# A change to a kernel

A Trainium2 kernel in Tile. Each change is traced through the code before it is run; then its result is given, and at the end why.

## The inputs

From the reference program:

~~~python
D_MODEL = 1024
BATCH = 1
SEQ = 512
DEPTH = 1
CHUNK = 64
EPS = 1e-6
POOL_WINDOWS = (2, 4, 8, 16)
POOL_WIDTH = D_MODEL
POOL_GROUP = POOL_WIDTH // len(POOL_WINDOWS)
LRU_WIDTH = D_MODEL
LRU_BLOCKS = 16
LRU_BLOCK = LRU_WIDTH // LRU_BLOCKS
CONV_WIDTH = 4
LRU_C = 8.0
SB_HEADS = 8
SB_HEAD_DIM = 128
SB_WIDTH = SB_HEADS * SB_HEAD_DIM
Q_BLOCK = 128
N_BRANCH = 3
IN_COLS = POOL_WIDTH + LRU_WIDTH + 3 * SB_WIDTH + N_BRANCH * D_MODEL
D_FF = ((8 * D_MODEL + 3 * 256 - 1) // (3 * 256)) * 256
kernel_name = "hybrid_pool_rglru_stickbreak_block"
_drawn_inputs = setup_inputs
def setup_inputs(seed: int = 0) -> dict:
    key = jax.random.key(seed)
    ks = jax.random.split(key, 24)
    f32 = jnp.float32
    nrm = lambda k, shape, s: jax.random.normal(k, shape, f32) * s
    u = jax.random.uniform(ks[13], (DEPTH, LRU_WIDTH), f32, minval=0.9, maxval=0.999)
    p = u ** (1.0 / LRU_C)
    lru_lambda = jnp.log(p) - jnp.log1p(-p)
    return {
        "x": nrm(ks[0], (BATCH, SEQ, D_MODEL), 1.0),
        "norm_mix": 1.0 + nrm(ks[1], (DEPTH, D_MODEL), 0.02),
        "w_in": nrm(ks[2], (DEPTH, D_MODEL, IN_COLS), D_MODEL ** -0.5),
        "b_gate": nrm(ks[3], (DEPTH, N_BRANCH * D_MODEL), 0.01),
        "w_pool": nrm(ks[4], (DEPTH, len(POOL_WINDOWS), POOL_GROUP, POOL_GROUP), POOL_GROUP ** -0.5),
        "pool_scale": 1.0 + nrm(ks[5], (DEPTH, POOL_WIDTH), 0.1),
        "conv_w": nrm(ks[6], (DEPTH, CONV_WIDTH, LRU_WIDTH), CONV_WIDTH ** -0.5),
        "conv_b": nrm(ks[7], (DEPTH, LRU_WIDTH), 0.01),
        "w_rg": nrm(ks[8], (DEPTH, LRU_BLOCKS, LRU_BLOCK, LRU_BLOCK), LRU_BLOCK ** -0.5),
        "b_rg": nrm(ks[9], (DEPTH, LRU_WIDTH), 0.01),
        "w_ig": nrm(ks[10], (DEPTH, LRU_BLOCKS, LRU_BLOCK, LRU_BLOCK), LRU_BLOCK ** -0.5),
        "b_ig": nrm(ks[11], (DEPTH, LRU_WIDTH), 0.01),
        "lru_lambda": lru_lambda,
        "q_norm": 1.0 + nrm(ks[14], (DEPTH, SB_HEAD_DIM), 0.02),
        "k_norm": 1.0 + nrm(ks[15], (DEPTH, SB_HEAD_DIM), 0.02),
        "w_branch": nrm(ks[16], (DEPTH, N_BRANCH, D_MODEL, D_MODEL), D_MODEL ** -0.5),
        "w_out": nrm(ks[17], (DEPTH, D_MODEL, D_MODEL), D_MODEL ** -0.5),
        "norm_ffn": 1.0 + nrm(ks[18], (DEPTH, D_MODEL), 0.02),
        "w_ffn_gate": nrm(ks[19], (DEPTH, D_MODEL, D_FF), D_MODEL ** -0.5),
        "w_ffn_up": nrm(ks[20], (DEPTH, D_MODEL, D_FF), D_MODEL ** -0.5),
        "w_ffn_down": nrm(ks[21], (DEPTH, D_FF, D_MODEL), D_FF ** -0.5),
    }
def setup_inputs(seed=0):
    import zlib
    import numpy as np
    out = dict(_drawn_inputs(seed))
    spreads = {}
    factors = {'norm_mix': 3.849,
     'b_gate': 8.0,
     'b_rg': 56.405,
     'b_ig': 48.043,
     'q_norm': 8.0,
     'k_norm': 8.0,
     'norm_ffn': 4.571,
     'conv_b': 6.204}
    for name, (base, spread) in spreads.items():
        noise = np.random.default_rng([zlib.crc32(name.encode()), seed]).standard_normal(out[name].shape)
        drawn = base * np.exp(spread * noise) if base else spread * noise
        out[name] = __import__('jax').numpy.asarray(drawn.astype(out[name].dtype))
    for name, factor in factors.items():
        out[name] = (out[name] * factor).astype(out[name].dtype)
    return out
~~~

## The kernel

This version passes the check below. Parts that the changes do not touch are left out, as marked.

~~~python
from contextlib import ExitStack, nullcontext
import concourse.bass as bass
import concourse.tile as tile
from concourse import mybir
from concourse.masks import make_identity
from concourse._compat import with_exitstack
F32 = mybir.dt.float32
F32R = mybir.dt.float32r
BF16 = mybir.dt.bfloat16
AF = mybir.ActivationFunctionType
ALU = mybir.AluOpType
AX = mybir.AxisListType
# ... lines 13 to 15 left out
D = 1024
KT = D // P
# ... lines 18 to 21 left out
HD = 128
# ... lines 23 to 30 left out
H = S // 2
# ... lines 32 to 53 left out
def layer_kernel(ctx: ExitStack, tc: tile.TileContext, x, xt, vecs, w_in, w_qkv7, w_gate7, w_pool, w_rg, w_ig,
# ... lines 55 to 103 left out
    def split_w(raw, shape, n):
# ... lines 105 to 109 left out
        with tc.high_priority(60):
            act(hi, raw, AF.Copy)
            los.append(dve.tensor_tensor(lo, raw, hi.bitcast(F32), ALU.subtract).ins)
        return hi, lo
    def add_direct(key, src, a, b):
        def make(n):
            raw = wp.tile([P, a, b], F32, tag="raw", name="raw" + n)
            raws.append(nc.sync.dma_start(raw, src).ins)
            return split_w(raw, [P, a, b], n)
        specs.append((key, make))
    def add_chunk256(key, ap, c0):
        add_direct(key + (0,), cols(ap, 0, 4, c0, 256), 4, 256)
        add_direct(key + (1,), cols(ap, 4, 4, c0, 256), 4, 256)
# ... lines 123 to 153 left out
    def add_seven(un, nm, i):
        u, pieces, shape = UNITS[un]
        last = i == pieces - 1
        def make(n):
# ... lines 158 to 166 left out
            if last:
                if un < 3:
                    seven_load(un + 1, {"S1": ("21",), "S3": ("11",), "S4": ("12",), "22": ("22",)}.get(nm, ()))
                elif un == 3 and nm == "11":
                    with tc.issue_after(add.ins):
                        seven_load(un + 1, ("21", "11"))
                elif un == 3:
                    seven_load(un + 1, {"12": ("12",), "S2": ("22",)}.get(nm, ()))
            return parts
        specs.append((("seven", u, nm, i), make))
    def add_then(f):
        specs[-1] = (specs[-1][0], lambda n, make=specs[-1][1]: (make(n), f())[0])
    for n in range(4):
        add_direct(("first", n), cols(w_in, 2 * n, 2, 5120, 512), 2, 512)
    for c in range(2, 4):
        add_gate(0, c)
    for n in (0, 1, 2, 4, 3, 5, 6, 7):
        if n < 4:
            add_lru(n)
        else:
            add_gate(1, n - 4)
    add_then(lambda: seven_load(0, ("21", "11", "12", "22")))
    for n, (u, pieces, _) in enumerate(UNITS):
        for nm in ORDER:
            for i in range(pieces):
                add_seven(n, nm, i)
    for c in POOL:
        add_pool(c)
    for br in BRANCHES[:2]:
        for c in range(4):
            add_branch(br, c)
    BORDER = ((0, "11"), (0, "S1"), (1, "S1"), (0, "S2"), (0, "12"), (0, "S3"), (1, "11"),
              (0, "S4"), (1, "S2"), (0, "22"), (1, "12"), (1, "S4"), (1, "S3"), (1, "22"))
    BY, BX = {}, {}
    BNEXT = {"11": ("21", BY), "S1": ("11", BX), "S2": ("12", BX)}
    def bsrc(u, nm):
        return w_br7[u, CH[nm], KH[nm]]
    def add_branch7(u, nm):
        def make(n):
            if nm in ("12", "22"):
                t = wp.tile([P, 2, 4, P], F32, tag="raw", name="raw" + n)
                nc.sync.dma_start(t, bsrc(u, nm))
            else:
                t = (BY if nm in ("11", "S3") else BX)[u]
            parts = split_w(t, [P, 2, 4, P], n)
            if nm in BNEXT:
                m, buf = BNEXT[nm]
                nc.gpsimd.dma_start(buf[u], bsrc(u, m), accum_op=ALU.add)
            return parts
        specs.append((("b7", u, nm), make))
    for u, nm in BORDER:
        add_branch7(u, nm)
    for c, half in ((0, 0), (1, 0), (0, 1), (1, 1), (2, 0), (2, 1), (3, 0), (3, 1)):
        add_direct(("out", c, half), cols(w_out, 4 * half, 4, c * 256, 256), 4, 256)
    for c in range(NDIRECT):
        add_chunk256(("fg", c), w_fg, c * 256)
        add_chunk256(("fu", c), w_fu, c * 256)
    n_before_down = len(specs)
    for e in range(2):
        add_direct(("fd", e), cols(w_fd, 0, 2, e * 512, 512), 2, 512)
    ready = {}
    state = {"i": 1, "stop": n_before_down, "many": True}
    def emit_next():
        i = state["i"]
        if i >= len(specs):
            return
        state["i"] = i + 1
        key, make = specs[i]
        with tc.high_priority((320 if key[:2] == ("seven", 2) else AHEAD) if i > 6 else 0):
            ready[key] = make(str(i))
    def weights(*key):
        while key not in ready:
            emit_next()
        while len(ready) < 3 and state["i"] < state["stop"]:
            emit_next()
        return ready.pop(key)
    def mm3(ps, lh, ll, rh, rl, start, stop, skip=False, b=H):
# ... lines 244 to 250 stand in the diff
            for k in range(4):
                for n, (a, b) in enumerate(((0, 0), (0, 1), (1, 0))):
                    nc.tensor.matmul(o, a_[a][:, w, k, :], il2(b_[b][:, k, :]),
                                     start=first and n == k == 0,
                                     stop=last and n == 2 and k == 3, skip_group_check=True)
    vt = cst.tile([P, NV], F32, tag="vt", name="vt")
    def vcol(name, i=0):
        o = VOFF[name] + i
        return vt[:, o:o + 1]
    warm = cst.tile([P, P], BF16, tag="warm", name="warm")
    dve.memset(warm, 1.0)
    idn = cst.tile([P, P], F32, tag="idn", name="idn")
    make_identity(nc, idn)
    ones = cst.tile([P, P], F32, tag="ones", name="ones")
    nc.gpsimd.memset(ones, 1.0)
    mhalf = cst.tile([P, 32], F32, tag="mhalf", name="mhalf")
    nc.gpsimd.memset(mhalf, -0.5)
    def rsqrt(y, ms, n, sfx, t=None, eng=dve):
        if t is None:
            t = cst.tile([P] + list(n), F32, tag="rsq" + sfx[0], name="rsq" + sfx, bufs=2)
        e = mhalf[:, 0:n[0]] if len(n) == 1 else mhalf[:, 0:8].rearrange("p (a b) -> p a b", a=2)
        nc.gpsimd.tensor_tensor(t, ms, e, ALU.pow)
        eng.tensor_tensor(y, t, t, ALU.mult)
        eng.tensor_tensor(y, y, ms, ALU.mult)
        eng.tensor_scalar(y, y, -0.5, 1.5, ALU.mult, ALU.add)
        eng.tensor_tensor(y, y, t, ALU.mult)
    merged = []
    pairs = []
    bg = []
    abg = []
    def nothing():
        pass
    def tick(n=1):
        for _ in range(n):
            if abg:
                abg.pop(0)()
            for _ in range(1 + (len(bg) > 8 and "many" in state)):
                if bg:
                    bg.pop(0)()
    def half_chunk(pss, key, half, rhs, nticks, lo_last=False):
        wh, wl = weights(*key, half)
        if lo_last:
            for lo in range(2):
                for j in range(2):
                    for k in range(4 * half, 4 * half + 4):
                        for w, r in (((wl, 0),) if lo else ((wh, 0), (wh, 1))):
                            nc.tensor.matmul(pss[j], w[:, k % 4, j * P:(j + 1) * P], il(rhs[k][r]),
                                             start=k == 0 and not lo and r == 0,
                                             stop=k == KT - 1 and bool(lo))
            return
        if key == ("br", BRANCHES[0], 0):
            for j in range(2):
                cs = slice(j * P, (j + 1) * P)
                for r in range(2):
                    for k in range(4 * half, 4 * half + 4):
                        for w in ((wh,) if r else (wh, wl)):
                            nc.tensor.matmul(pss[j], w[:, k % 4, cs], il(rhs[k][r]),
                                             start=k == r == 0 and w is wh,
                                             stop=k == KT - 1 and r == 1)
                tick(nticks)
            return
        for j in range(2):
# ... lines 313 to 320 stand in the diff
        if pool is None:
            return [pmm.tile([P, S], F32, tag="mm", name=nm + f"_{j}") for j in range(2)]
        t = pool.tile([P, 2, S], F32, tag="mm", name=nm)
        return t if pair else [t[:, j, :] for j in range(2)]
    def chan_chunk(key, rhs, nticks=0, pool=None, pair=False):
        pss = chunk_psum(key, pool, pair)
        for half in range(2):
            half_chunk(pss if type(pss) is list else [pss[:, j, :] for j in range(2)], key, half, rhs,
                       nticks)
        return pss
    def merge(br, c, pss, gts):
        for j in range(2):
            if br == BRANCHES[0]:
                if j == 0:
                    pair = mp.tile([P, 2, S], F32, tag="m", name=f"m{c}")
                    pairs.append(pair)
                m = pair[:, j, :]
                dve.scalar_tensor_tensor(two(m), two(gts[j]), 1.0, in_order(pss[j]), ALU.add, ALU.mult)
                merged.append(m)
            else:
                m = merged[2 * c + j]
                dve.scalar_tensor_tensor(two(gts[j]), two(gts[j]), 1.0, in_order(pss[j]), ALU.add, ALU.mult)
                dve.tensor_tensor(m, m, gts[j], ALU.add)
    qd = {(t, i): dr.tile([S, 512], F32, tag=f"qd{t}{i}", name=f"qd{t}{i}")
          for t in range(3) for i in range(2)}
    gd = {(br, c): dr.tile([2 * P, S], F32, tag=f"gd{br}{c}", name=f"gd{br}{c}")
          for br in range(2) for c in range(4)}
    gd2 = {(cc, j): dr.tile([P, 2, S], F32, tag=f"gd2{cc}{j}", name=f"gd2{cc}{j}")
           for cc in range(2) for j in range(2)}
    yd = [[dr.tile([P, 4, S], F32R, tag=f"yd{p_}{i}", name=f"yd{p_}{i}") for i in range(2)]
          for p_ in "hl"]
    HH = [hp.tile([P, 4, S], F32R, tag=f"HH{i}", name=f"HH{i}") for i in range(2)]
    HL = [hp.tile([P, 4, S], F32R, tag=f"HL{i}", name=f"HL{i}") for i in range(2)]
    hn = [(HH[k // 4][:, k % 4, :], HL[k // 4][:, k % 4, :]) for k in range(KT)]
    qrs = cst.tile([P, 2, 4, 8], F32, tag="qrs", name="qrs")
    qss = cst.tile([P, 4, 8], F32, tag="qss", name="qss")
    invpos = cst.tile([P, 16], F32, tag="invpos", name="invpos")
    qg = cst.tile([P, 1], F32, tag="qg", name="qg")
    cpos = cst.tile([P, 8], F32, tag="cpos", name="cpos")
    cneg = cst.tile([P, 8], F32, tag="cneg", name="cneg")
    bhalf = cst.tile([P, 16], F32, tag="bhalf", name="bhalf")
    brg = cst.tile([P, 8], F32, tag="brg", name="brg")
    with ExitStack() as first:
        ap0 = first.enter_context(tc.tile_pool(name="ap0", bufs=1))
        pools["ap0"] = ap0
        pb = first.enter_context(tc.tile_pool(name="pb", bufs=4, space=PSUM))
        def w4(shape, name, dt=F32):
            return b4(shape, name, "w", dt)
        def t4(shape, name, dt=F32):
            return b4(shape, name, "t", dt)
        wps = pb.tile([P, 2, S], F32, tag="mm", name="warm_ps")
        for i in range(WARM):
            nc.tensor.matmul(wps[:, 0, :], warm, warm.unsqueeze(1).to_broadcast([P, 4, P]), start=True, stop=True)
        xp = [w4([2, S], f"xt{n}") for n in range(4)]
        xts = [xp[k // 2][:, k % 2, :] for k in range(KT)]
        hu = []
        def load_xt(k):
            nc.sync.dma_start(xts[k], xt[k * P:(k + 1) * P, :])
        def make_h(k):
            t = t4([2, S], f"hu{k}", F32R)
            hh, hl = t[:, 0, :], t[:, 1, :]
            gcol = vcol("norm_mix", k)
            act(hh, xts[k], AF.Copy, scale=gcol)
            dve.scalar_tensor_tensor(hl, xts[k], gcol, hh.bitcast(F32), ALU.mult, ALU.subtract)
            hu.append((hh, hl))
        hi0, lo0 = (t.rearrange("p (a b) -> p a b", a=2) for t in weight_tiles("whi0", "wlo0"))
        raw0 = wp.tile([P, 2, 512], F32, tag="raw", name="raw0")
        ready["first", 0] = hi0, lo0
        src0 = cols(w_in, 0, 2, 5120, 512)
        nc.sync.dma_start(vt, vecs)
        for k in range(2):
            load_xt(k)
            (nc.sync if k else nc.scalar).dma_start(raw0[:, k, :], src0[:, k, :])
            dve.tensor_copy(hi0[:, k, :], raw0[:, k, :])
# ... lines 395 to 404 left out
        for k in range(5, KT):
# ... lines 406 to 424 left out
        def rms_broadcast():
            ps = pb.tile([P, 2, S], F32, tag="mm", name="rbps")[:, 0, :]
# ... lines 427 to 437 left out
        def norm_h(n):
            t = xp[n]
            for kk in range(2):
                k = 2 * n + kk
                dve.scalar_tensor_tensor(t[:, kk, :], xts[k], vcol("norm_mix", k), rb,
# ... lines 443 to 490 left out
        def gate_store(br, c, pss, scaled):
            gt = b4([2, S], f"gt{br}{c}")
            for j in range(2):
                o = two(gt[:, j, :])
                g = in_order(pss[j])
# ... lines 496 to 518 left out
        def lru_chunk(c):
# ... lines 520 to 533 left out
            def split():
                st["h"], st["l"] = b4([2, S], f"xch{c}", "b", F32R), b4([2, S], f"xcl{c}", "b", F32R)
                dve.tensor_copy(st["h"], xc)
                st["lo"] = dve.tensor_tensor(st["l"], xc, st["h"].bitcast(F32), ALU.subtract).ins
                st["r"], st["i"] = b4([2, S], f"lr{c}"), b4([2, S], f"li{c}")
            def gates():
                ps = [pb.tile([P, 2, S], F32, tag="mm", name=f"lg{c}{j}") for j in range(2)]
# ... lines 541 to 567 left out
        def behind_lo(c):
            return tc.issue_after(lru[c]["lo"])
        def lru_exp(cs):
            for c in cs:
# ... lines 572 to 575 left out
            for c in cs:
# ... lines 577 to 601 left out
        pss = [chunk_psum(("gate", 0, c), pb) for c in range(2)]
        for k in range(KT):
            if k % 2 == 0:
                wh, wl = weights("first", k // 2)
            for w, x_ in ((wh, 0), (wl, 0), (wh, 1)):
                for n in range(4):
                    nc.tensor.matmul(pss[n // 2][n % 2], w[:, k % 2, n * P:(n + 1) * P], il(hu[k][x_]),
                                     start=k == 0 and w is wh and x_ == 0,
                                     stop=k == KT - 1 and x_ == 1)
            if k == 3:
                input_rms()
        bg.append(rms_broadcast)
        bg.extend([lambda n=n: norm_h(n) for n in range(4)])
        bg[2:2] = [lambda: gate_store(0, 0, pss[0], False)]
        bg[4:4] = [lambda: gate_store(0, 1, pss[1], False)]
        pss.append(chan_chunk(("gate", 0, 2), hu, 2, pb))
        bg.append(lambda: gate_store(0, 2, pss[2], False))
        bg.extend([lru_constants, load_lru_weights])
        pss.append(chan_chunk(("gate", 0, 3), hu, 2, pb))
        gate_store(0, 3, pss[3], False)
        tick(len(bg))
        def gate1(c):
            gate_store(1, c, chan_chunk(("gate", 1, c), hn, 1, pb), True)
        def step(*fs):
            bg.append(lambda: [f() for f in fs])
# ... lines 627 to 646 left out
        bg.extend(prepare_t())
# ... lines 648 to 652 left out
        def post(t, i, j, r):
# ... lines 654 to 659 left out
            for a in range(2):
                for n in range(4):
                    cs = slice(n * HD, (n + 1) * HD)
                    act(z[:, a, cs], r[:, a, cs], AF.Square, accum_out=sums[:, a, n:n + 1])
            if t == 0 and i > j:
                state["last"] = lambda: turn(t, i, j, r, z)
# ... lines 666 to 670 left out
            bg.append(lambda: post2(t, i, j, r, z, sums))
# ... lines 672 to 688 left out
        def tok_product(t, nm, ps, first):
            bh, bl = BQ[WITH[nm]]
            for i in range(2):
                ah, al = weights("seven", t, nm, i)
                tick()
                for a in range(2):
                    ts_ = slice(a * P, (a + 1) * P)
                    for kk in range(2):
                        k = 2 * i + kk
                        for n, (b_, a_) in enumerate(((bh, ah), (bh, al), (bl, ah))):
                            nc.tensor.matmul(ps[:, a, :], b_[:, k, ts_], il(a_[:, kk, :]),
                                             start=first and n == k == 0, stop=n == 2 and k == 3,
                                             skip_group_check=True)
                    tick()
        for t in VKQ:
            ps = {}
            r = {}
            def snap(key, src):
                r[key] = b4([2, 512], f"r{t}{key[0]}{key[1]}")
                with tc.high_priority(EARLY):
                    state["snap"] = act(two(r[key]), in_order(src), AF.Copy, scale=-1.0 if key[0] else 1.0)
            def post_behind(key):
                with tc.issue_after(state["snap"].ins):
                    post(t, *key, r[key])
            def final(key, src):
                v = two(r[key])
                dve.tensor_tensor(v, v, in_order(src), ALU.subtract if key[0] else ALU.add)
                if (t, key) == (0, (1, 0)):
                    state["last"] = lambda v=r[key]: post(0, 1, 0, v)
                elif (t, key) != (0, (0, 0)):
                    bg.append(lambda t=t, key=key, v=r[key]: post(t, *key, v))
            def bank(nm):
                ps[nm] = pb.tile([P, 2, 512], F32, tag="mm", name=f"ps_q{t}{nm}")
                return ps[nm]
            for nm in ORDER:
# ... lines 724 to 744 left out
                if (t, nm) == (VKQ[0], "S3"):
                    def last_scan():
                        for j in range(2):
                            with tc.issue_after(los[j - 5]):
# ... lines 749 to 758 left out
        for cc in range(2):
            tx, ty = (b4([2, S], f"g{n}{cc}", "bw"[cc]) for n in "xy")
            if cc:
                dve.memset(pb.tile([P, 2, S], F32, tag="mm", name="skip_g")[:, 0, 0:1], 0.0)
            Y = pb.tile([P, 2, S], F32, tag="mm", name=f"ps_gy{cc}")
            X = pb.tile([P, 2, S], F32, tag="mm", name=f"ps_gx{cc}")
# ... lines 765 to 772 left out
            for nm in ORDER:
# ... lines 774 to 782 left out
                if (cc, nm) == (0, "S4"):
                    state["last"]()
                if (cc, nm) == (1, "S1"):
                    with tc.issue_after(los[-1]):
                        state["last"]()
                if (cc, nm) == (1, "12"):
                    q_scales()
        while bg:
# ... lines 791 to 806 left out
    with ExitStack() as mix:
# ... lines 808 to 852 left out
        def pool_back(g, j):
            wh, wl = pool_w[g]
            hl = pool_p[g]
            ps = paux.tile([P, S], F32, tag="aux", name=f"pps{g}{j}")
            for kk in range(2):
                cs = slice(j * P, (j + 1) * P)
                mm3(ps, wh[:, kk, cs], wl[:, kk, cs], hl[kk][0], hl[kk][1], kk == 0, kk == 1)
# ... lines 860 to 865 left out
        def queue_pool_back(g):
            for j in range(2):
                bg.append(lambda j=j: pool_back(g, j))
            if g == POOL[1]:
                bg.append(lambda: load_pool_weights(1))
        def pool_chunk(g):
            pss = chan_chunk(("pool", g), hn, 1)
            us = [evac_u(pss[j], f"up{g}{j}", g == POOL[3]) for j in range(2)]
# ... lines 874 to 878 left out
            bg.extend([lambda: mean(0), lambda: mean(1)])
            if g != POOL[0]:
                queue_pool_back(POOL[POOL.index(g) - 1])
                back = bg[-3 if POOL.index(g) == 2 else -2]
                bg[bg.index(back)] = lambda: (back(), split.pop(0)())
            else:
                bg.append(lambda: split.pop(0)())
# ... lines 886 to 890 left out
        def branch(br, c, rhs):
            with tc.issue_after(raws[-1]) if (br, c) == (1, 2) else nullcontext():
# ... lines 893 to 897 left out
        def head_tasks(h):
# ... lines 899 to 939 left out
            def scores(a):
# ... lines 941 to 943 left out
                for i in ZORDER[a]:
# ... lines 945 to 949 left out
                    mm3(z[:, c0:c0 + n], qh[:, ii], ql[:, ii], kh[:, 0:n], kl[:, 0:n], True, True, b=64)
# ... lines 951 to 954 left out
                for i in ZORDER[a]:
                    _, c0, n = ZSEG[i]
                    cs = slice(c0, c0 + n)
                    zs, Ki, Ai = z[:, cs], K[:, cs], A[:, cs]
# ... lines 959 to 968 left out
            def wtrans():
# ... lines 970 to 984 left out
                state["wtl", h] = lo.ins
            def yout():
                ps = paux.tile([P, S], F32, tag="aux", name=f"py{h}")
                vh, vl = st["v"]
                for k in range(3):
                    t, c0, q0 = WTSEG[k]
                    ws = slice(c0, c0 + (4 - q0) * P)
                    mm3(ps[:, q0 * P:], vh[:, k, :], vl[:, k, :], wth[t][:, ws], wtl[t][:, ws],
# ... lines 993 to 1022 left out
        def third_part(n):
            y, b = ysb[n + 4], ysb[n][:, H:S]
            hl = [slot_ld(f"B34{p_}{n}", (2, H), F32R) for p_ in "hl"]
            with tc.issue_after(state["wtl", min(n + 5, 7)]):
# ... lines 1027 to 1073 left out
        tick(max(len(bg), len(abg)))
        del state["many"]
    pmms.close()
    fp = ctx.enter_context(tc.tile_pool(name="fp", bufs=4, space=PSUM, reuse_waits="tile"))
    for n in range(2):
        nc.vector.memset(fp.tile([P, 2, S], F32, tag="mm", name=f"skip{n}")[:, 0, 0:1], 0.0)
    mt = [None] * KT
    with ExitStack() as third:
        ap2 = third.enter_context(tc.tile_pool(name="ap2", bufs=4, reuse_waits="tile"))
        bg.extend([lambda n=n: third_part(n) for n in range(4)] + [lambda n=n: fourth_part(n) for n in range(4)])
# ... lines 1084 to 1116 left out
        for u, nm in BORDER:
            z, half, first_, sn, ts_ = plan[nm]
            if (u, z) not in bank:
                bank[u, z] = fp.tile([P, 2, S], F32, tag="mm", name=f"ps_b{z}{u}")
# ... lines 1121 to 1123 left out
            for w in range(2):
                o = ps[:, w, half * H:(half + 1) * H]
                for k in range(4):
                    for n, (x_, y_) in enumerate(((0, 0), (0, 1), (1, 0))):
                        nc.tensor.matmul(o, ah[x_][:, w, k, :], il2(b[k][y_]), start=first_ and n == k == 0,
                                         stop=n == 2 and k == 3, skip_group_check=True)
            if sn is not None:
                if (u, sn) not in snaps:
                    snaps[u, sn] = ap2.tile([P, 2, S], F32, tag="t", name=f"bt{u}{sn}")
                with tc.high_priority(EARLY):
                    act(two2(snaps[u, sn][:, :, ts_]), in_order2(ps[:, :, hi]), AF.Copy,
                        scale=-1.0 if sn and (u, sn) in gated else 1.0)
            if nm in ("S2", "S3") and (u, sn) in gated:
                gate7(u, sn)
            tick()
            if nm == "S4":
                merge7(u, 0, ps)
            if nm == "22":
                merge7(u, 1, ps)
    late.close()
    with ExitStack() as ffn:
        gp = ffn.enter_context(tc.tile_pool(name="gp", bufs=GBUFS))
        def g4(shape, name, dt=F32):
            return gp.tile([P] + shape, dt, tag="g", name=name)
        def small(name, bufs=1, tag=None, dt=F32):
            return gp.tile([P, S], dt, tag=tag or name, name=name, bufs=bufs)
        onesr = cst.tile([P, P], F32R, tag="onesr", name="onesr")
        act(onesr, ones, AF.Copy)
        sqsum = small("sqsum")
        rb2 = small("rb2")
        x1p = {}
        x1 = []
        h2 = []
        for c in range(4):
            xr = g4([2, S], f"xr{c}")
            nc.sync.dma_start(xr, xt[2 * c * P:(2 * c + 2) * P, :].rearrange("(j p) t -> p j t", p=P))
            if c == 0:
                psh = [chunk_psum(("out", n), fp) for n in range(2)]
                for half in range(2):
                    for n in range(2):
                        half_chunk(psh[n], ("out", n), half, mt, 0, n == half == 0)
            pss = psh[c] if c < 2 else chan_chunk(("out", c), mt, pool=fp)
            hh = g4([2, S], f"h2h{c}", F32R)
            hl = g4([2, S], f"h2l{c}", F32R)
            for j in range(2):
                k = 2 * c + j
                if c % 2 == 0:
                    x1p[c // 2, j] = mp.tile([P, 2, S], F32, tag="m", name=f"x1{c}{j}")
                t = x1p[c // 2, j][:, c % 2, :]
                dve.tensor_tensor(two(t), in_order(pss[j]), two(xr[:, j, :]), ALU.add)
                x1.append(t)
                gcol = vcol("norm_ffn", k)
                act(hh[:, j, :], t, AF.Copy, scale=gcol)
                dve.scalar_tensor_tensor(hl[:, j, :], t, gcol, hh[:, j, :].bitcast(F32), ALU.mult,
                                         ALU.subtract)
                h2.append((hh[:, j, :], hl[:, j, :]))
                if k == 0:
                    act(sqsum, t, AF.Square)
                else:
                    sq = small(f"sq2{k}", 2, "sq2")
                    act(sq, t, AF.Square)
                    dve.tensor_tensor(sqsum, sqsum, sq, ALU.add)
        def rms2():
            sh = small("sqh", 2, "sq2", F32R)
            sl = small("sql", 2, "sq2", F32R)
            act(sh, sqsum, AF.Copy)
            dve.tensor_tensor(sl, sqsum, sh.bitcast(F32), ALU.subtract)
            ps = fp.tile([P, 2, S], F32, tag="mm", name="ps_rms2")[:, 0, :]
            nc.tensor.matmul(ps, onesr, sh, start=True, stop=False)
            nc.tensor.matmul(ps, onesr, sl, start=False, stop=True)
            ms = small("ms2", 2, "sq2")
            t = small("rst2", 2, "sq2")
            dve.tensor_scalar(ms, ps, 1.0 / D, EPS, ALU.mult, ALU.add)
            tc.keep_in_program_order(nc.scalar.preload_act_table_set("natural_log_exp_and_others"))
            act(t, ms, AF.Ln)
            act(t, t, AF.Exp, scale=-0.5)
            dve.tensor_tensor(rb2, t, t, ALU.mult)
# ... lines 1201 to 1206 stand in the diff
            for j in range(2):
                b = BN.setdefault((k // 4, j), None)
                if b is None:
                    b = BN[k // 4, j] = corner([4, H], f"hn{k // 4}{j}")
                js = slice(j * H, (j + 1) * H)
                dve.scalar_tensor_tensor(b[:, k % 4, :], x1[k][:, js], vcol("norm_ffn", k),
                                         rb2[:, js], ALU.mult, ALU.mult)
        def split_b(nm, key, which=0):
            h, l = g4([4, H], f"B{which}{nm}h", F32R), g4([4, H], f"B{which}{nm}l", F32R)
            act(h, BN[key], AF.Copy)
            dve.tensor_tensor(l, BN[key], h.bitcast(F32), ALU.subtract)
            B[which, nm] = h, l
        def diff_b(nm, x, y, sign=1.0):
            BN[nm] = corner([4, H], f"hn{nm}")
            if sign > 0:
                dve.tensor_tensor(BN[nm], BN[x], BN[y], ALU.subtract)
            else:
                dve.scalar_tensor_tensor(BN[nm], BN[x], sign, BN[y], ALU.mult, ALU.subtract)
        def prepare_b():
            nrm = [lambda k=k: norm2(k) for k in range(8)]
            return nrm[:4] + [lambda: split_b("11", (0, 0))] + nrm[4:] + [
                lambda: split_b("21", (1, 0)),
                lambda: diff_b("T1", (0, 0), (0, 1)),
                lambda: diff_b("T2", "T1", (1, 1), -1.0),
                lambda: split_b("T2", "T2"),
                lambda: split_b("T1", "T1"),
                lambda: diff_b("T3", (1, 1), (0, 1)),
                lambda: split_b("T3", "T3"),
                lambda: split_b("22", (1, 1)),
                lambda: diff_b("T4", "T2", (1, 0), -1.0),
                lambda: split_b("T4", "T4")]
        FROM = {"S1": "21", "S3": "11", "S4": "S2"}
        SUMS = {"S2": (("S3", "11", "21", ALU.add), ("S2", "S3", "22", ALU.add)),
                "S1": (("S1", "21", "22", ALU.add),),
                "S4": (("S4", "12", "S2", ALU.add),)}
        DOWN = NF // 2
        NU = DOWN - NDIRECT - NTOK
        steps = [(u, nm, i) for u in range(NU) for nm in ORDER for i in range(2 if u < NTOK else 1)]
        raw = {}
        A = {}
        made = [0, 0]
        def usrc(u, nm, i):
            return w_fgu7[u, CH[nm], KH[nm], i]
        def load_a(u):
            if u >= NTOK:
                for nm in ("11", "21", "22", "12"):
                    raw[u, nm, 0] = t = corner([2, 4, P], f"w{u}_{nm}")
                    nc.sync.dma_start(t, w_fgl7[u - NTOK, CH[nm], KH[nm]])
                return
            for nm, base, more in (("21", "21", "22"), ("S3", "11", "21") if u == 0 else ("11", "11", None)):
                for i in range(2):
                    raw[u, nm, i] = t = corner([2, 512], f"w{u}_{nm}{i}")
                    nc.sync.dma_start(t, usrc(u, base, i))
                    if more:
                        nc.gpsimd.dma_start(t, usrc(u, more, i), accum_op=ALU.add)
                if (u, nm) == (0, "21"):
                    load_raw(u, "11")
                    load_raw(u, "12")
        def load_raw(u, nm):
            for i in range(2):
                raw[u, nm, i] = t = (corner([2, 512], f"w{u}_{nm}{i}") if (u, nm, i) == (0, "12", 1) else
                                     wp.tile([P, 2, 512], F32, tag="raw", name=f"w{u}_{nm}{i}"))
                state["raw"] = nc.sync.dma_start(t, usrc(u, nm, i)).ins
        def make_s2(u, i):
            raw[u, "S2", i] = t = g4([2, 512], f"w{u}_S2{i}")
            dve.tensor_tensor(t, raw[u, "21", i], raw[u, "11", i], ALU.add)
        def make_a(upto):
            while made[0] < min(upto, len(steps)):
                u, nm, i = steps[made[0]]
                made[0] += 1
                while made[1] < min(u + (1 if (u, nm) in ((0, "11"), (0, "12"), (0, "S2"), (0, "S1")) else 2), NU):
                    with tc.issue_after(state["raw"]) if made[1] == 1 else nullcontext():
                        load_a(made[1])
                    made[1] += 1
# ... lines 1281 to 1291 left out
                if (u, nm, i) == (0, "12", 0):
                    with tc.issue_after(state["lo"]):
# ... lines 1294 to 1302 left out
        def split_a(src, n, shape=(2, 4, P)):
            if len(shape) == 2:
                h, l = (t.rearrange("p (k c) -> p k c", k=shape[0]) for t in weight_tiles("wh" + n, "wl" + n))
            else:
                h, l = (t.rearrange("p (w k c) -> p w k c", w=2, k=4)
                        for t in weight_tiles("wh" + n, "wl" + n))
            act(h, src, AF.Copy)
            state["lo"] = dve.tensor_tensor(l, src, h.bitcast(F32), ALU.subtract).ins
# ... lines 1311 to 1333 left out
        def seven(c):
            a = g4([2, S], f"act{c}")
            tx, ty = g4([2, S], f"tx{c}"), g4([2, S], f"ty{c}")
            Y = fp.tile([P, 2, S], F32, tag="mm", name=f"ps_y{c}")
            X = fp.tile([P, 2, S], F32, tag="mm", name=f"ps_x{c}")
# ... lines 1339 to 1348 left out
            for n, (nm, ps, half, first, t, ts_, src, ss) in enumerate(plan):
                make_a(n0 + n + 3)
                product(A.pop((u, nm, 0)), B[0, WITH[nm]], ps, half, first, True)
                if t is not None:
                    last = act(two2(t[:, :, ts_]), in_order2(src[:, :, ss]), AF.Copy).ins
# ... lines 1354 to 1361 left out
                if toload and nm in LOADS.get(u - NTOK, ()):
                    with tc.issue_after(last):
                        load_act()
            acts[c] = a
        ad = [dr.tile([4, S // 32, 4096], F32, tag=f"ad{u}", name=f"ad{u}") for u in range(NTOK)]
        toload = []
        tail = []
        LOADS = {0: ("S4",), 1: ("S2",)}
        def load_act():
            c = toload.pop(0)
            u, m = divmod(c - NDIRECT, 2)
            acts[c] = t = g4([2, S], f"act{c}")
            for w in range(2):
                nc.sync.dma_start(t[:, w].rearrange("p (b i) -> p b i", i=32),
                                  ad[u][2 * m + w].rearrange("b (p i) -> p b i", i=32))
        def seven_tok(u):
            v = {}
            def bank(n):
                return fp.tile([P, 2, 512], F32, tag="mm", name=f"ps_{n}{u}")
            def snap(key, ps):
                v[key] = g4([2, 512], f"v{u}{key[0]}{key[1]}")
                return act(two(v[key]), in_order(ps), AF.Copy).ins
            def add(key, ps):
                dve.tensor_tensor(two(v[key]), two(v[key]), in_order(ps), ALU.add)
            def done(j):
                g, t = v["g", j], v["u", j]
                act(g, g, AF.Silu)
                dve.scalar_tensor_tensor(t, t, -1.0, g, ALU.mult, ALU.mult)
                dve.transpose(g.rearrange("p a c -> p (a c)"), t.rearrange("p a c -> p (a c)"))
                for h in range(2):
                    n = 4 * (2 * j + h)
                    nc.gpsimd.dma_start(ad[u][:, n:n + 4].rearrange("m b (j i) -> (b j) m i", i=P),
                                        g[:, h].rearrange("p (m i) -> p m i", i=P))
            def finish(j):
                if u < NTOK - 1:
                    done(j)
                else:
                    tail.append(lambda: done(j))
            ps = {}
            n0 = steps.index((u, "11", 0))
            for n, nm in enumerate(ORDER):
                dst = {"S2": "11", "S3": "11", "S4": "S1"}.get(nm, nm)
                if dst == nm:
                    ps[nm] = bank({"11": "yh", "12": "xl", "S1": "xh", "22": "yl"}[nm])
                bh, bl = B[0, WITH[nm]]
                for i in range(2):
                    make_a(n0 + 2 * n + i + 3)
                    ah, al = A.pop((u, nm, i))
                    for a in range(2):
                        ts_ = slice(a * P, (a + 1) * P)
                        for kk in range(2):
                            k = 2 * i + kk
                            for m, (b_, a_) in enumerate(((bh, ah), (bh, al), (bl, ah))):
                                nc.tensor.matmul(ps[dst][:, a, :], b_[:, k, ts_], il(a_[:, kk, :]),
                                                 start=dst == nm and m == k == 0, stop=m == 2 and k == 3,
                                                 skip_group_check=True)
                if nm == "11":
                    snap(("g", 0), ps["11"])
                elif nm == "12":
                    add(("g", 0), ps["12"])
                elif nm == "S2":
                    last = snap(("g", 1), ps["11"])
                elif nm == "S1":
                    snap(("u", 1), ps["S1"])
                elif nm == "S3":
                    last = snap(("u", 0), ps["11"])
                    add(("u", 1), ps["11"])
                elif nm == "S4":
                    add(("g", 1), ps["S1"])
                    finish(1)
                else:
                    add(("u", 0), ps["22"])
                    finish(0)
                if toload and nm in ("S2", "S3"):
                    with tc.issue_after(last):
                        load_act()
# ... lines 1438 to 1444 stand in the diff
            if c == NDIRECT - 1:
                make_a(3)
            a = g4([2, S], f"act{c}")
            def direct_act(j, c=c, a=a, pg=pg, pu=pu):
                sg = small(f"sg{c}{j}", 2, "sq2")
                dve.tensor_tensor(two(sg), in_order(pg[j]), two(rb2), ALU.mult)
                act(sg, sg, AF.Silu)
                dve.tensor_tensor(two(sg), two(sg), in_order(pu[j]), ALU.mult)
                dve.tensor_tensor(a[:, j, :], sg, rb2, ALU.mult)
            if c < NDIRECT - 1:
                direct_act(0), direct_act(1)
            acts[c] = a
        tick(len(bg))
        after = {(0, 1): lambda: direct_act(0), (0, 2): lambda: direct_act(1)}
        for u in range(NTOK):
            seven_tok(u)
        for c in range(NDIRECT + 2 * NTOK, DOWN):
            if c == DOWN - 1:
                ah, al = g4([2, S], "ah", F32R), g4([2, S], "al", F32R)
                act(ah, acts[0], AF.Copy)
                dve.tensor_tensor(al, acts[0], ah.bitcast(F32), ALU.subtract)
            seven(c)
        state["stop"] = len(specs)
        pds = []
        for m in range(4):
            t = fp.tile([P, 2, S], F32, tag="mm", name=f"ps_d{m}")
            pds += [t[:, 0, :], t[:, 1, :]]
        DORDER = ("11", "12", "S1", "S2", "S3", "S4", "22")
        SETS = ((0, 0), (0, 1), (None, 2), (1, 0), (1, 1))
        USE = (((0, 0, 0, 4), (1, 1, 0, 4), (2, 2, 0, 2)), ((2, 2, 2, 2), (3, 0, 0, 4), (4, 1, 0, 4)))
        dsets = [(nm, n) for nm in DORDER for n in range(5)]
        DX, DY, DR, DA = {}, {}, {}, {}
        def dsrc(nm, n):
            return w_fd7[CH[nm], KH[nm], n]
        def dload(nm, n, buf):
            buf[n] = t = (g4 if n == 2 else lambda sh, name: corner(sh, name))([2, 4, P], f"dw{nm}{n}")
            nc.sync.dma_start(t, dsrc(nm, n))
        def dadd(nm, n, buf):
            return nc.gpsimd.dma_start(buf[n], dsrc(nm, n), accum_op=ALU.add).ins
        NEXT = {"11": ("21", DY), "S1": ("11", DX), "S2": ("12", DX)}
        dmade = [0, 0]
        def dfetch(upto):
            while dmade[1] < min(upto, len(dsets)):
                nm, n = dsets[dmade[1]]
                dmade[1] += 1
                if nm in ("12", "22"):
                    DR[nm, n] = t = wp.tile([P, 2, 4, P], F32, tag="raw", name=f"dr{nm}{n}")
                    nc.sync.dma_start(t, dsrc(nm, n))
        def make_d(upto):
            while dmade[0] < min(upto, len(dsets)):
                nm, n = dsets[dmade[0]]
                dmade[0] += 1
                dfetch(dmade[0])
                if nm in ("12", "22"):
                    t = DR.pop((nm, n))
                else:
                    t = (DY if nm in ("11", "S3") else DX)[n]
                DA[nm, n] = split_a(t, f"d{nm}{n}")
                if nm in NEXT:
                    m, buf = NEXT[nm]
                    last = dadd(m, n, buf)
                    if (nm, n) == ("11", 4):
                        dload("21", 2, DX)
                        with tc.issue_after(last):
                            dadd("22", 2, DX)
                dfetch(dmade[0] + 2)
        def in_place(dst, sign, op, other):
            return [lambda kh=kh: [tc.keep_in_program_order(
                dve.scalar_tensor_tensor(t, t, sign, o, ALU.mult, op)) for t, o in zip(ablk(dst[0], kh, dst[1]), ablk(other[0], kh, other[1]))]
                    for kh in range(3)]
        def both(nm, i, j):
            return [lambda kh=kh: split_d2(nm, kh, i, j) for kh in range(3)]
        bg.extend([lambda: [dload("11", n, DY) for n in range(5)],
                   lambda: [dload("21", n, DX) for n in (0, 1, 3, 4)],
# ... lines 1519 to 1524 left out
        for e in range(2):
            wh, wl = weights("fd", e)
            if e == 0:
                for n in range(3):
                    bg.pop(0)()
            make_d(e + 1)
            for j in range(4):
                m = 4 * e + j
                cs = slice(j * P, (j + 1) * P)
                for kk in range(2):
                    mm3(pds[m], wh[:, kk, cs], wl[:, kk, cs], ah[:, kk, :], al[:, kk, :], kk == 0, kk == 1)
# ... lines 1536 to 1540 left out
        tick(len(bg))
# ... lines 1542 to 1545 left out
        XY = {(q, z): fp.tile([P, 2, S], F32, tag="mm", name=f"ps_d{z}{q}")
# ... lines 1547 to 1557 left out
        def piece(nm, q, use, ps, half, first, last, ws=(0, 1)):
            n, kh, k0, nk = use
            a_, b_ = DA[nm, n], DB[nm, kh]
            for w in ws:
                o = ps[:, w, half * H:(half + 1) * H]
                for k in range(nk):
                    for i, (a, b) in enumerate(((0, 0), (0, 1), (1, 0))):
                        nc.tensor.matmul(o, a_[a][:, w, k0 + k, :], il2(b_[b][:, k, :]),
                                         start=first and i == k == 0,
                                         stop=last and i == 2 and k == nk - 1, skip_group_check=True)
# ... lines 1568 to 1641 left out
~~~

## The check

Each version is built for the chip and then run in the instruction-level simulator with its race detector on. The run must end, and the outputs must be finite and agree with the reference within bounds. A version can fail by a data race, a semaphore race, a deadlock, NaN or inf, wrong values, a read of memory that it has not written, or a refusal by the build. The simulator fills memory that was never written with NaN and refuses most reads of bytes that still belong to an earlier tile. Tile gives a tile its slot at its first write; tiles of one tag take their slots in the order in which the code first writes them, while other ready work may be reordered; a deadlock over slots is found when the kernel is built.

## Change 1, to the kernel above

~~~diff
--- before.py
+++ after.py
@@ -244,7 +244,7 @@
         rh, rl = il(rh, b), il(rl, b)
         nc.tensor.matmul(ps, lh, rh, start=start, stop=False, skip_group_check=skip)
         nc.tensor.matmul(ps, lh, rl, start=False, stop=False, skip_group_check=skip)
-        nc.tensor.matmul(ps, ll, rh, start=False, stop=stop, skip_group_check=skip)
+        return nc.tensor.matmul(ps, ll, rh, start=False, stop=stop, skip_group_check=skip)
     def product(a_, b_, ps, half, first, last, ws=(0, 1)):
         for w in ws:
             o = ps[:, w, half * H:(half + 1) * H]
@@ -313,8 +313,11 @@
             for kk in range(4):
                 k = 4 * half + kk
                 cs = slice(j * P, (j + 1) * P)
-                mm3(pss[j], wh[:, kk, cs], wl[:, kk, cs], rhs[k][0], rhs[k][1],
-                    k == 0, k == KT - 1)
+                mm = mm3(pss[j], wh[:, kk, cs], wl[:, kk, cs], rhs[k][0], rhs[k][1],
+                         k == 0, k == KT - 1)
+                if (key, k, j) == (("fg", 0), 6, 0):
+                    with tc.issue_after(mm.ins):
+                        state["mid"]()
             tick(nticks)
     def chunk_psum(key, pool, pair=False):
         nm = "ps_" + "_".join(map(str, key))
@@ -1201,6 +1204,7 @@
             dve.tensor_tensor(rb2, rb2, ms, ALU.mult)
             dve.tensor_scalar(rb2, rb2, -0.5, 1.5, ALU.mult, ALU.add)
             dve.tensor_tensor(rb2, rb2, t, ALU.mult)
+        state["mid"] = rms2
         BN = {}
         B = {}
         def norm2(k):
@@ -1438,7 +1442,7 @@
                 if (u, n) in after:
                     after[u, n]()
             toload.extend(range(NDIRECT + 2 * u, NDIRECT + 2 * u + 2))
-        bg.extend([lambda: None, rms2] + prepare_b())
+        bg.extend([lambda: None, lambda: None] + prepare_b())
         for c in range(NDIRECT):
             pg = chan_chunk(("fg", c), h2, 3, fp)
             pu = chan_chunk(("fu", c), h2, 3, fp)
~~~

### Trace

1. The diff, hunk by hunk.
- `mm3`: its third matmul is now returned. No operand changes.
- `half_chunk`: the result is bound to `mm`. At `(key, k, j) == (("fg", 0), 6, 0)`, `state["mid"]()` runs inside `tc.issue_after(mm.ins)`.
- After `rms2`: `state["mid"] = rms2`.
- `bg.extend`: the second entry, `rms2`, becomes `lambda: None`. `rms2` touches tag "sq2" (2 slots), one `fp` tile of tag "mm", and `rb2`.

2. The return value. Other callers (`scores`, `yout`, `pool_back`, the "fd" loop) call `mm3` as a statement. The handle has `.ins`, as the results of `dve.tensor_tensor(...)` and `act(...)` do elsewhere in the code. This closes.

3. Does the trigger fire, and once only? `chan_chunk(("fg", c), h2, 3, fp)` runs `half` 0 and 1. `k = 4 * half + kk` equals 6 only at half 1, kk 2. `lo_last` is False and the key is not `("br", BRANCHES[0], 0)`, so control reaches the changed loop. `key` there is the pair `("fg", 0)`, because the half is a separate argument. It fires once, at half 1, j 0. `state["mid"]` was set earlier in the `ffn` block, so the lookup succeeds.

4. Can the two matmuls of `rms2` inside the open group of `pg[0]` spoil it? `[P, 2, S]` fp32 is 4096 bytes per partition, two 2 KiB banks; four buffers take all eight. The order of "mm" tiles around here is out 0, out 1, out 2, out 3, fg 0, then `ps_rms2`. The sixth reuses the slot of out 1, whose reader is the `in_order(pss[j])` add into `x1`, a predecessor of `sqsum` in any case. It is a different bank from that of `pg[0]`. The Trainium skill's PSUM page limits the clearing done by `first_mm` to the one bank that the output lies in, so the partial sum of `pg[0]` stands.

5. Does `issue_after` close a cycle? It adds edges on the engine of `mm`, TensorE, and so only to the two matmuls with `onesr`. They wait for `sh` and `sl`, made from `sqsum`, which needs the out chunks and the `xr` tiles. None of these needs a later matmul of fg 0. In "sq2", `ms` follows `sh` and `t` follows `sl`; their last readers are those same matmuls, and `ps` is read only into `ms`. No cycle is seen.

6. Who writes `rb2` before its first read? The writers are in `rms2`: `dve.tensor_tensor(rb2, t, t, ALU.mult)` and the lines after it. The readers are `norm2`, by `rb2[:, js]`, and `direct_act`. The queue is now None, None, `norm2(0)`, `norm2(1)`, `norm2(2)`, `norm2(3)`, `split_b("11", ...)`, and so on.

7. The pops by hand. `tick(nticks)` stands in the body of `for j`, with nticks 3. "many" was deleted from `state` when the mix block ended, so one entry goes per tick.
- half 0, j 0: None, None, `norm2(0)`.
- half 0, j 1: `norm2(1)`, `norm2(2)`, `norm2(3)`.
- half 1, j 0: kk 0, kk 1, then kk 2 calls `rms2`; the tick comes after kk 3.

Four `norm2` calls are therefore traced before the one call that writes `rb2`. In the version before, the first three pops were None, `rms2`, `norm2(0)`, which gave the right order.

8. Could entries left in `bg` delay this? Four leftovers would be needed to keep `norm2(0)` past six pops. The out chunks use nticks 0 and pop nothing. The earlier entries, `third_part` and `fourth_part`, belong to the block of `ap2`, and `mt` must be full before the out products. Some lines that drain the queue are left out, but these printed dependencies leave no room for four leftovers.

9. Could the scheduler still put the write first? Dependencies follow the traced order, so the read in `norm2(0)` has no producer, and the later write to `rb2` is at most ordered after it. `rb2 = small("rb2")` has its own tag with one buffer and no earlier write. A tile gets its slot at its first write, so this read meets a tile with no written bytes: NaN if the bytes were never used, or an earlier pool's data.

10. Weighing. The PSUM group, the slots and the added edges hold. The read of `rb2` before any write is met on every schedule, and first, through `scalar_tensor_tensor` in `norm2(0)`. The forecast is a read of unwritten memory, reported when built or when simulated; NaN in the outputs would be only its later sign.

Verdict before the run: it reads memory that it has not written, or goes out of bounds (chance of passing: 3 in 100).

### Result

The version read memory that it had not written, or went out of bounds.

~~~text
RuntimeError: Attempt to read data for sbuf tensor rb2_5160 (id: 752) accessed memory that's potentially conflicting with
  - g031_4520 (line 801, id: 680)
~~~

## Trying a fix

Steps 6 to 9 found this: `rb2_5160` (id 752) is read by `norm2(0)` unwritten, over bytes still owned by `g031_4520` (id 680; its line 801 is left out). A repair must queue every `norm2` after `rms2`, six pops in, without making the queue end later.

~~~diff
--- before.py
+++ after.py
@@ -1228,6 +1228,6 @@
                 dve.scalar_tensor_tensor(BN[nm], BN[x], sign, BN[y], ALU.mult, ALU.subtract)
         def prepare_b():
-            nrm = [lambda k=k: norm2(k) for k in range(8)]
-            return nrm[:4] + [lambda: split_b("11", (0, 0))] + nrm[4:] + [
+            nrm = [lambda k=k: (norm2(k), norm2(k + 1)) for k in range(0, 8, 2)]
+            return nrm[:2] + [lambda: split_b("11", (0, 0))] + nrm[2:] + [
                 lambda: split_b("21", (1, 0)),
                 lambda: diff_b("T1", (0, 0), (0, 1)),
@@ -1443,5 +1443,5 @@
                     after[u, n]()
             toload.extend(range(NDIRECT + 2 * u, NDIRECT + 2 * u + 2))
-        bg.extend([lambda: None, lambda: None] + prepare_b())
+        bg.extend([lambda: None] * 6 + prepare_b())
         for c in range(NDIRECT):
             pg = chan_chunk(("fg", c), h2, 3, fp)
~~~

Both ticks of half 0 now pop six empty entries, so `norm2(0)` comes first in the tick after `rms2`. Pairing the eight `norm2` calls keeps 21 entries, and `split_b("21", ...)` stays twelfth, so tiles of tag "g" and corners keep their order. The remaining risk is a slot or ordering fault around the moved `rms2`, hidden until now; step 4 and step 5 argue against one. Chance of passing: 88 in 100.

The patched version passed the check.

The run confirms that the `rb2` read is gone and that `rms2` at `(("fg", 0), 6, 0)` passes the check; it was not run on a chip. The patch cures the fault and keeps the move, giving up normalisation work in half 0's two ticks. The message does not name `norm2(0)`; that reader comes from the trace. That a repair "must" keep the queue's end is a precaution.

## Why change 1 failed

The rule comes from the check: the simulator refuses most reads of bytes that still belong to an earlier tile. A read traced before the tile's first write has no producer to wait for. Before the change, `rms2` stood in `bg` ahead of `prepare_b()`, which protected the same `norm2` lines.

A chip would be harmed too: by the code, `norm2` would multiply by whatever those bytes hold, so the normalised operands `BN` would be wrong (not run).

The trace in hindsight. Step 7's hand count of the pops decided it, and step 9 drew the right rule. Recounted, the six pops and the trigger at half 1, kk 2, hold.

The result settles step 9's either-or: the bytes belonged to an earlier tile. The result agrees with step 8, since with four leftovers `norm2(0)` would have come after `rms2`. The patched version does not test it, because leftovers would only put `norm2(0)` later still.

To carry over. When a change moves a producer out of a work queue to a fixed trigger point, count the pops that occur before the trigger and check that no consumer still queued is among them.
